# A change to a kernel

A Trainium2 kernel in Tile. Each change is traced through the code before it is run; then its result is given, and at the end why.

## The inputs

From the reference program:

~~~python
D_MODEL = 2048
BATCH = 1
SEQ = 256
DEPTH = 1
LRU_WIDTH = D_MODEL
LRU_HEADS = 16
LRU_HEAD_DIM = LRU_WIDTH // LRU_HEADS
CONV_W = 4
LRU_C = 8.0
HEAD_DIM = 128
N_Q_HEADS = 16
N_KV_HEADS = 4
GQA_GROUP = N_Q_HEADS // N_KV_HEADS
WINDOW = 128
ATTN_WIDTH = N_Q_HEADS * HEAD_DIM
KV_WIDTH = N_KV_HEADS * HEAD_DIM
N_BRANCHES = 2
C_IN = 2 * LRU_WIDTH + ATTN_WIDTH + 2 * KV_WIDTH + N_BRANCHES * D_MODEL
SPLITS = tuple(np.cumsum([LRU_WIDTH, LRU_WIDTH, ATTN_WIDTH, KV_WIDTH, KV_WIDTH]).tolist())
FFN_HIDDEN = int(math.ceil(8 * D_MODEL / 3 / 256) * 256)
N_MOD = 6
EPS = 1e-6
kernel_name = "hybrid_rglru_swa_sink_adaln_block"
_drawn_inputs = setup_inputs
def setup_inputs(seed: int = 0) -> dict:
    key = jax.random.key(seed)
    ks = jax.random.split(key, 24)
    f32 = jnp.float32
    def nrm(k, shape, scale):
        return jax.random.normal(k, shape, f32) * scale
    a0 = jax.random.uniform(ks[11], (DEPTH, LRU_WIDTH), f32, 0.9, 0.999)
    p0 = a0 ** (1.0 / LRU_C)
    lru_lambda = jnp.log(p0) - jnp.log1p(-p0)
    return {
        "x": nrm(ks[0], (BATCH, SEQ, D_MODEL), 1.0),
        "c": nrm(ks[1], (BATCH, D_MODEL), 1.0),
        "ada_w": nrm(ks[2], (DEPTH, D_MODEL, N_MOD * D_MODEL), D_MODEL ** -0.5),
        "ada_b": nrm(ks[3], (DEPTH, N_MOD * D_MODEL), 0.01),
        "norm1_g": 1.0 + nrm(ks[4], (DEPTH, D_MODEL), 0.02),
        "w_in": nrm(ks[5], (DEPTH, D_MODEL, C_IN), D_MODEL ** -0.5),
        "b_in": nrm(ks[6], (DEPTH, C_IN), 0.01),
        "conv_w": nrm(ks[7], (DEPTH, CONV_W, LRU_WIDTH), CONV_W ** -0.5),
        "conv_b": nrm(ks[8], (DEPTH, LRU_WIDTH), 0.01),
        "lru_wa": nrm(ks[9], (DEPTH, LRU_HEADS, LRU_HEAD_DIM, LRU_HEAD_DIM), LRU_HEAD_DIM ** -0.5),
        "lru_ba": nrm(ks[10], (DEPTH, LRU_WIDTH), 0.01),
        "lru_wx": nrm(ks[12], (DEPTH, LRU_HEADS, LRU_HEAD_DIM, LRU_HEAD_DIM), LRU_HEAD_DIM ** -0.5),
        "lru_bx": nrm(ks[13], (DEPTH, LRU_WIDTH), 0.01),
        "lru_lambda": lru_lambda,
        "sinks": nrm(ks[14], (DEPTH, N_Q_HEADS), 0.5),
        "w_lru_out": nrm(ks[15], (DEPTH, LRU_WIDTH, D_MODEL), LRU_WIDTH ** -0.5),
        "w_attn_out": nrm(ks[16], (DEPTH, ATTN_WIDTH, D_MODEL), ATTN_WIDTH ** -0.5),
        "w_o": nrm(ks[17], (DEPTH, D_MODEL, D_MODEL), D_MODEL ** -0.5),
        "norm2_g": 1.0 + nrm(ks[18], (DEPTH, D_MODEL), 0.02),
        "w_ffn_in": nrm(ks[19], (DEPTH, D_MODEL, 2 * FFN_HIDDEN), D_MODEL ** -0.5),
        "w_ffn_out": nrm(ks[20], (DEPTH, FFN_HIDDEN, D_MODEL), FFN_HIDDEN ** -0.5),
        "final_g": 1.0 + nrm(ks[21], (D_MODEL,), 0.02),
    }
def setup_inputs(seed=0):
    import zlib
    import numpy as np
    out = dict(_drawn_inputs(seed))
    spreads = {}
    factors = {'ada_b': 2.782,
     'norm1_g': 4.259,
     'b_in': 4.816,
     'conv_b': 5.821,
     'lru_ba': 40.35,
     'lru_bx': 27.97,
     'sinks': 7.97,
     'norm2_g': 4.583,
     'final_g': 7.701}
    for name, (base, spread) in spreads.items():
        noise = np.random.default_rng([zlib.crc32(name.encode()), seed]).standard_normal(out[name].shape)
        drawn = base * np.exp(spread * noise) if base else spread * noise
        out[name] = __import__('jax').numpy.asarray(drawn.astype(out[name].dtype))
    for name, factor in factors.items():
        out[name] = (out[name] * factor).astype(out[name].dtype)
    return out
~~~

## The kernel

This version passes the check below. Parts that the changes do not touch are left out, as marked.

~~~python
import math
from contextlib import ExitStack
import concourse.bass as bass
import concourse.tile as tile
from concourse import mybir
from concourse.masks import make_identity
from concourse._compat import with_exitstack
F32 = mybir.dt.float32
F32R = mybir.dt.float32r
AF = mybir.ActivationFunctionType
ALU = mybir.AluOpType
AX = mybir.AxisListType
PSUM = bass.MemoryType.PSUM
P = 128
D = 2048
S = 256
NK = D // P
HID = 5632
NH = HID // P
EPS = 1e-6
NEG = -1.0e30
QK = 128 ** -0.5
CH = 1024
V_C, V_N1, V_N2 = 0, 16, 32
V_BIN = 48
V_CW = V_BIN + 88
V_CB = V_CW + 64
V_BA, V_BX, V_LAM = V_CB + 16, V_CB + 32, V_CB + 48
V_ADA = V_CB + 64
V_SINK = V_ADA + 96
NV = V_SINK + 16
SL_U, SL_LG, SL_Q, SL_K, SL_V, SL_GL, SL_GA = 0, 4, 8, 12, 13, 14, 18
ADA_T = (0, 1, 2, 3, 4)
AHEAD, N_HI, N_LO, N_ADA, N_B4 = 6, 4, 3, 2, 25
N_H = 8
N_K = 1
N_WARM = (6, 15, 5)
N_WARM_2 = (2, 5)
N_PIECES, N_F, K_FIRST = 3, 4, 2
H_0 = 2.0
H_US = 0.07
AHEAD_T = 2.5
SLACK = (2.0, 2.0)
LATE = 1.0
T_START = (31.0, 33.0)
N_MADE, N_HOLD = 5, 4
N_SUM = (11, 8)
SEVEN = (6, 10, 12, 14, 18, 22, 24, 26, 30, 34)
SEVEN_1, SLAB_7, LAST_7 = (4, 6, 10, 12), 1, 2
TURNS = "--77-77-77-77-77--"
EARLY = NH - 2 * N_HOLD
ALL_M = 7
N_SPARE = 5
T_PE, T_DVE, T_ACT, T_DMA = 2.62 / 1024, 1.13 / 1024, 0.95 / 1024, 1.46 / 1024
@with_exitstack
def hybrid_layer(
    ctx: ExitStack, tc, vecs, x_t, x_r, ada_k, ada_t, ada_g, w_in, bv_row, bm_row, lru_w, w_lru, w_att, w_o,
    w_f1, w_f2a, w_f2d, w_f2b, w_f2c, fg_row, out,
):
    nc = tc.nc
    ctx.enter_context(tc.manual_schedule())
    const = ctx.enter_context(tc.tile_pool(name="const", bufs=1))
    wp = ctx.enter_context(tc.tile_pool(name="wp", bufs=1))
    bp = ctx.enter_context(tc.tile_pool(name="bp", bufs=N_B4 + N_H))
    ap_ = ctx.enter_context(tc.tile_pool(name="ap", bufs=1))
    sp = ctx.enter_context(tc.tile_pool(name="sp", bufs=2))
    ps = ctx.enter_context(tc.tile_pool(name="ps", bufs=8, space=PSUM))
    dp = ctx.enter_context(tc.tile_pool(name="dp", bufs=1, space=bass.MemoryType.DRAM))
    used = {"b4": 0, "m": 0}
    room = {"b4": N_B4 - 1, "m": 4}
    def free(b4=0, m=0):
        used["b4"] -= b4
        used["m"] -= m
    def b4(name, dt=F32, shape=(4, S)):
        used["b4"] += 1
        return bp.tile([P, *shape], dt, tag="b4", name=name)
    def h_tiles(name):
        ts = [bp.tile([P, 2, 2, S], F32R, tag="b4", name=f"{name}{i}") for i in range(N_H)]
        return [[ts[kt // 2][:, kt % 2, i, :] for i in range(2)] for kt in range(NK)]
    def sum_bank(name):
        return ps.tile([P, 512], F32, tag="bank", name=name)
    def wtile(name):
        return ps.tile([P, 2, S], F32, tag="bank", name=name)
    def mtile(name):
        used["m"] += 1
        return sum_bank(name)
    def f32(ap):
        return ap.bitcast(F32)
    def rows(t):
        return slice(t * P, (t + 1) * P)
    def early_root():
        nc.scalar.activation(sp.tile([P, 1], F32, tag="st", name="early"), eps_t, AF.Sqrt)
    vec = const.tile([P, NV], F32, name="vec")
    nc.sync.dma_start(vec, vecs)
    def load_x(name):
        ts = []
        for q in range(4):
            t = b4(f"{name}{q}")
            nc.sync.dma_start(t, x_t[:, 4 * q:4 * q + 4, :])
            ts.append(t)
        return ts
    xT = load_x("xT")
    first = [b4(f"ak{i}", F32, (NK // 2, P)) for i in range(2)]
    for i in range(2):
        nc.sync.dma_start(first[i], ada_k[i])
    ones = const.tile([P, P], F32, name="ones")
    nc.vector.memset(ones, 1.0)
    eps_t = const.tile([P, 1], F32, name="eps_t")
    nc.vector.memset(eps_t, EPS)
    ident = const.tile([P, P], F32, name="ident")
    make_identity(nc, ident)
    def keep_warm(n, of_w=False):
        warm = in_rows_of(wtile("warm")) if of_w else mtile("warm")
        for _ in range(n):
            nc.tensor.matmul(warm[:, 0:P], lhsT=ones, rhs=ones, start=True, stop=True)
        free(m=0 if of_w else 1)
    keep_warm(N_WARM[0])
    cact = const.tile([P, NK], F32, name="cact")
    nc.scalar.activation(cact, vec[:, V_C:V_C + NK], AF.Silu)
    early_root()
    crow = ap_.tile([P, D], F32, tag="pal", name="crow")
    c_ps = []
    for i in range(4):
        cs = slice(i * 512, (i + 1) * 512)
        nc.vector.tensor_tensor(
            crow[:, cs].rearrange("p (j n) -> p j n", n=P), ident.unsqueeze(1).broadcast_to([P, 4, P]),
            cact[:, 4 * i:4 * i + 4].unsqueeze(2).broadcast_to([P, 4, P]), op=ALU.mult,
        )
        c_ps.append(mtile(f"c_ps{i}"))
        nc.tensor.matmul(c_ps[i], lhsT=ones, rhs=crow[:, cs], start=True, stop=True)
    sqx = [b4(f"sqx{q}") for q in range(4)]
    def squares(q):
        for h in ((slice(0, 4),) if q < 3 else (slice(0, 2), slice(2, 4))):
            nc.scalar.activation(sqx[q][:, h, :], xT[q][:, h, :], AF.Square)
        a = sqx[q]
        for n in (2, 1):
            nc.vector.tensor_tensor(a[:, 0:n, :], a[:, 0:n, :], a[:, n:2 * n, :], op=ALU.add)
        if q in (1, 2):
            nc.vector.tensor_tensor(a[:, 0, :], a[:, 0, :], sqx[q - 1][:, 0, :], op=ALU.add)
    def c_rows(a, b):
        for i in range(a, b):
            nc.vector.tensor_copy(crow[:, i * 512:(i + 1) * 512], c_ps[i])
            free(m=1)
# ... lines 144 to 152 left out
    def sum_first(a, b):
        for k in range(a, b):
            nc.tensor.matmul(
                sc_ps, lhsT=cact[:, k:k + 1].broadcast_to([P, P]), rhs=first[k // 8][:, k % 8, :],
                start=k == 0, stop=k == NK - 1,
            )
    clock = {"pe": 0.0, "dve": 0.0, "act": 0.0, "dma": 0.0, "slack": SLACK[0]}
    def charge(dve=0.0, act=0.0):
        clock["dve"] = max(clock["dve"], clock["pe"]) + dve
        clock["act"] = max(clock["act"], clock["pe"]) + act
    def load_time(cols):
        clock["dma"] = max(clock["dma"], clock["pe"]) + cols * T_DMA
        return clock["dma"] + 2
    posts = []
    streams = []
    sides = []
    def run_posts():
        for g in list(posts):
            try:
                charge(*next(g))
            except StopIteration:
                posts.remove(g)
    class Side:
        def __init__(self, gen, most=1):
            self.gen, self.most = gen, most
            self.cost = next(gen)
        def fits(self):
            c = self.cost
            return all(n == 0 or used[k] + n <= room[k] for k, n in zip(("b4", "m"), c[2:4])) and (len(c) < 5 or c[4]())
        def advance(self, force=False):
            if self.cost is None or not (force or self.fits()):
                return False
            charge(*self.cost[:2])
            self.cost = next(self.gen, None)
            return True
        def finish_to(self, there):
            while not there():
                assert self.advance(True)
        def finish(self, meanwhile):
            while self.cost is not None:
                if not self.advance():
                    clock["pe"] += 1
                    meanwhile()
    def run_sides(end):
        for s in sides:
            for _ in range(s.most):
                if s.cost is None:
                    break
                if max(clock["dve"], clock["pe"]) + s.cost[0] > end + clock["slack"]:
                    if s.fits():
                        return
                    break
                if max(clock["act"], clock["pe"]) + s.cost[1] > end + clock["slack"] or not s.advance():
                    break
    class Item:
        def __init__(self, src, cols, mm, post=None, keep=False, weight=1, used=None, before=()):
            self.src, self.cols, self.mm, self.post, self.keep, self.weight = src, cols, mm, post, keep, weight
            self.used, self.before = slice(*(used or (0, cols))), list(before)
            self.sums = None
    items = []
    live = {}
    at = {"fill": 0, "add": 0, "load": 0, "made": 0, "hi": 0, "lo": 0}
    def do_sum(j):
        def do(i):
            if items[i].sums is not None:
                items[i].sums[j]()
                load_time(CH)
        return do
    def do_load(i):
        src, cols = items[i].src, items[i].cols
        if callable(src):
            live[i] = [None, None, None, 0.0]
            return
        raw = wp.tile([P, CH], F32, tag="raw", name=f"raw{i}", bufs=AHEAD - 1)
        cs = items[i].used
        nc.sync.dma_start(raw[:, cs], src)
        live[i] = [raw, None, None, load_time(cs.stop - cs.start)]
    def do_made(i):
        src = items[i].src
        if callable(src):
            clock["dve"] = max(clock["dve"], live[i - 1][3])
            live[i][0], t = src(i)
            charge(t, 0)
            live[i][3] = clock["dve"]
    def do_hi(i):
        cs, keep = items[i].used, items[i].keep
        if keep:
            hi = b4(f"hi{i}", F32R, (CH,))
        else:
            hi = wp.tile([P, CH], F32R, tag="hi", name=f"hi{i}", bufs=N_HI)
        nc.scalar.copy(hi[:, cs], live[i][0][:, cs])
        clock["act"] = max(clock["act"], live[i][3])
        charge(0, (cs.stop - cs.start) * T_ACT)
        live[i][1], live[i][3] = hi, clock["act"]
    def do_lo(i):
        cs, keep = items[i].used, items[i].keep
        if keep:
            lo = b4(f"lo{i}", F32R, (CH,))
        else:
            lo = wp.tile([P, CH], F32R, tag="lo", name=f"lo{i}", bufs=N_LO)
        raw, hi = live[i][0], live[i][1]
        nc.vector.tensor_tensor(lo[:, cs], raw[:, cs], f32(hi[:, cs]), op=ALU.subtract)
        clock["dve"] = max(clock["dve"], live[i][3])
        charge((cs.stop - cs.start) * T_DVE, 0)
        live[i][2], live[i][3] = lo, clock["dve"]
    def upto(what, fn, n):
        while at[what] < min(n, len(items)):
            fn(at[what])
            at[what] += 1
    def step(i):
# ... lines 263 to 268 left out
        upto("lo", do_lo, i + N_LO)
        if items[min(i + N_LO, len(items)) - 1].keep:
            run_posts()
        upto("fill", do_sum(0), i + N_SUM[0])
        upto("add", do_sum(1), i + N_SUM[1])
        for stage in it.before:
            charge(*stage())
        for h in streams:
            h.fetch()
        _, hi, lo, t = live.pop(i)
        clock["pe"] = max(clock["pe"], t)
        end = clock["pe"] + it.cols * T_PE * it.weight
        it.mm(hi, lo)
        run_sides(end)
        clock["pe"] = end
        if it.post is not None:
            posts.append(it.post())
    def in_rows_of(bank):
        return bank.rearrange("p j n -> p (j n)")
    def mm3(ps, l, r, start, stop):
        (lh, ll), (rh, rl) = l, r
        nc.tensor.matmul(ps, lhsT=lh, rhs=rh, start=start, stop=False, skip_group_check=True)
        nc.tensor.matmul(ps, lhsT=lh, rhs=rl, start=False, stop=False, skip_group_check=True)
        nc.tensor.matmul(ps, lhsT=ll, rhs=rh, start=False, stop=stop, skip_group_check=True)
    def add_slab(slab, name, act, k0, k1, post, in_rows=False, before=None, late=0):
        banks = []
        def products(a, b):
            def go(hi, lo):
                if a == k0 + late and before is not None:
                    before()
                if a == k0:
                    banks.extend(wtile(f"{name}_{k0}_{i}") for i in range(2))
                parts = [(kt, f) for kt in range(a, b) for f in range(2 if in_rows else 4)]
                if b == k1:
                    parts.sort(key=lambda p: p[1])
                for kt, f in parts:
                    first, last = kt == k0, kt == k1 - 1
                    ah, al = act(kt)
                    c0 = (kt - a) * 512
                    if in_rows:
                        w = (hi[:, c0:c0 + 512], lo[:, c0:c0 + 512])
                        mm3(banks[f].rearrange("p j n -> p (j n)"), (ah[:, rows(f)], al[:, rows(f)]), w, first, last)
                    else:
                        cs = slice(c0 + f * P, c0 + (f + 1) * P)
                        mm3(banks[f // 2][:, f % 2, :], (hi[:, cs], lo[:, cs]), (ah, al), first and f % 2 == 0, last)
            return go
        for a in range(k0, k1, 2):
            b = min(a + 2, k1)
            items.append(Item(
                slab[:, a * 512:b * 512], (b - a) * 512, products(a, b), (lambda: post(banks)) if b == k1 else None,
            ))
    SUMS = 4
    def seven(loads, block, by_k, act, bank, begin, end, post=None):
        got = {}
        where = {(k, n): (k, n * 512) if by_k else (n, k * 512) for k in range(2) for n in range(2)}
        def products(*jobs):
            def go(hi, lo):
                for a, c0, to in jobs:
                    shared = to in "pqru"
                    w = [h[:, c0:c0 + 512] for h in (hi, lo)]
                    mm3(bank(to), act(a), w, begin and shared, end and shared)
            return go
        def fill():
            x = got["x"] = wp.tile([P, CH], F32, tag="araw", name="wx", bufs=N_ADA)
            for j in range(2):
                nc.gpsimd.dma_start(x[:, j * 512:(j + 1) * 512], block(0, 1))
        def add():
            for j in range(2):
                nc.gpsimd.dma_start(got["x"][:, j * 512:(j + 1) * 512], block(j, j), accum_op=ALU.add)
        def first(i):
            return got["x"], 0
        def second(i):
            def raw(*kn):
                l, c0 = where[kn]
                return live[i - 3 + l][0][:, c0:c0 + 512]
            y = b4("wy", F32, (CH,))
            free(b4=1)
            nc.vector.tensor_tensor(y[:, 0:512], got["x"][:, 0:512], raw(1, 1), op=ALU.add)
            nc.vector.tensor_tensor(y[:, 512:], y[:, 0:512], raw(1, 0), op=ALU.add)
            return y, 1.3
        plain = ((0, (0, 0), "p"), (1, (1, 0), "00"), (6, (1, 1), "01"))
        for l in range(2):
            jobs = [(a, where[kn][1], to) for a, kn, to in plain if where[kn][0] == l]
            cs = [where[kn][1] for _, kn, _ in plain if where[kn][0] == l]
            used = (min(cs), max(cs) + 512)
            items.append(Item(
                loads[l][:, slice(*used)], CH, products(*jobs), weight=0.25 * len(jobs), used=used,
            ))
        items.append(Item(first, CH, products((3, 0, "r"), (5, 512, "u")), weight=0.5))
        items[-1].sums = fill, add
        items.append(Item(second, CH, products((4, 0, "q"), (2, 512, "10")), post, weight=0.5))
    def sums_of(to, a11, a12, a21, a22):
        s1, s2, s3, s4 = (to[:, i, :] for i in range(SUMS))
        nc.vector.tensor_tensor(s1, a21, a22, op=ALU.subtract)
        nc.vector.tensor_tensor(s3, a11, a21, op=ALU.subtract)
        nc.vector.tensor_tensor(s2, s1, a11, op=ALU.subtract)
        nc.vector.tensor_tensor(s4, a12, s2, op=ALU.add)
    modc = const.tile([P, 6, NK], F32, name="modc")
    class Halves:
        def __init__(self, srcs):
            self.srcs, self.got, self.n, self.own = srcs, [], 0, 0
            self.spare, self.limit, self.ahead = lambda: False, len(srcs), AHEAD_T
        def fetch(self):
            while self.n < min(len(self.srcs), self.limit) and clock["dma"] < clock["pe"] + self.ahead:
                if self.own < N_ADA:
                    t = wp.tile([P, CH], F32, tag="araw", name=f"aw{self.n}", bufs=N_ADA)
                    self.own += 1
                    kind = "own"
                elif self.spare():
                    t = b4(f"aw{self.n}", F32, (CH,))
                    kind = "b4"
                else:
                    return
                nc.sync.dma_start(t, self.srcs[self.n])
                self.n += 1
                self.got.append((t, kind, load_time(CH)))
        def here(self):
            return bool(self.got) and self.got[0][2] < clock["pe"] + LATE
        def take(self):
            t, kind, _ = self.got.pop(0)
            if kind == "own":
                self.own -= 1
            else:
                free(b4=1)
            return t
    cols_done = set()
    def ada_cols(todo, halves):
        yield 0, 0
        for group in todo:
            for j in range(2):
                for m, kt in group:
                    v = V_ADA + m * NK + kt
                    dst = modc[:, m, kt:kt + 1]
                    if not halves.got:
                        halves.fetch()
                    yield CH * T_DVE + 0.1, 0, 0, 0, halves.here
                    r = halves.take()
# ... lines 406 to 408 left out
                    )
                    halves.fetch()
            for m, kt in group:
                if m in (1, 4):
# ... lines 413 to 416 left out
    def hact(kt):
        while kt not in h_done:
            if not hmod.advance() and not ada.advance():
                clock["pe"] += 1
                halves.fetch()
        return h[kt]
    normed = set()
    h_done = set()
    def x_norm(kt, n):
        x = xT[kt // 4][:, kt % 4:kt % 4 + n, :]
        nc.vector.tensor_tensor(x, x, rx.unsqueeze(1).broadcast_to([P, n, S]), op=ALU.mult)
        normed.update(range(kt, kt + n))
    hx = {}
    def h_f32(kt):
        tj = hx[kt] = sp.tile([P, S], F32, tag="t2", name=f"hx{kt}")
        nc.scalar.activation(
            tj, xT[kt // 4][:, kt % 4, :], AF.Identity, bias=modc[:, 0, kt:kt + 1], scale=modc[:, 1, kt:kt + 1],
        )
    def h_low(kt):
        nc.vector.tensor_tensor(h[kt][1], hx[kt], f32(h[kt][0]), op=ALU.subtract)
        h_done.add(kt)
# ... lines 438 to 458 left out
        free(b4=4)
        make_mask()
    START = [s + g for g in range(4) for s in (SL_U, SL_LG)] + [SL_K, SL_V] + list(range(SL_Q, SL_Q + 4))
# ... lines 462 to 489 left out
    def piece_ready(i):
        def before():
            if i == N_PIECES - 1:
                sides[:0] = mix
                halves.spare = lambda: False
                clock["slack"] = SLACK[1]
        return before
    bvb = []
    def load_bias():
        bvb.append(b4("bvb", F32, (512,)))
        nc.sync.dma_start(bvb[0], bv_row.partition_broadcast(P))
    class First:
        def __init__(self, slabs):
            self.slabs, self.w, self.banks = slabs, {}, []
        def load(self, kt):
            for n, s in enumerate(self.slabs):
                if n % 2 == 0:
                    t = b4(f"wf{kt}{n}", F32, (2, 512))
                self.w[kt, n] = t[:, n % 2, :]
                nc.sync.dma_start(t[:, n % 2, :], w_in[s][:, kt * 512:(kt + 1) * 512])
# ... lines 510 to 522 left out
        def post(self, n):
            for _ in start_post(0, self.slabs[n])(self.banks[n]):
                pass
            if n > 1:
                free(m=2)
# ... lines 528 to 550 left out
    def ada_rows():
        got = Halves([ada_g[kt, :, j * CH:(j + 1) * CH] for kt in range(NK) for j in range(2)])
        got.spare = lambda: len(got.got) - got.own < N_SPARE
# ... lines 554 to 556 left out
        pa = ap_.tile([P, D], F32, tag="pal", name="pa")
# ... lines 558 to 579 left out
    nsp = const.tile([P, NK], F32, name="nsp")
    psp = const.tile([P, NK], F32, name="psp")
    def decay(_):
        lam = vec[:, V_LAM:V_LAM + NK]
        e_ = sp.tile([P, NK], F32, tag="sm", name="e_")
        z_ = sp.tile([P, NK], F32, tag="sm2", name="z_")
        w_ = sp.tile([P, NK], F32, tag="sm3", name="w_")
# ... lines 587 to 629 left out
        waiting = []
        def sigmoids():
            for ps, dst, i, vb in waiting:
                for j in range(2):
                    h = 4 * g + 2 * i + j
                    nc.scalar.activation(dst[:, 2 * i + j, :], ps[:, j, :], AF.Sigmoid, bias=vec[:, vb + h:vb + h + 1])
            waiting.clear()
            free(m=2)
# ... lines 638 to 649 left out
        free(b4=1)
# ... lines 651 to 674 left out
        free(b4=5)
# ... lines 676 to 681 left out
        free(b4=1)
        y_hi[g], y_lo[g] = yh, yl
    masks = []
    def make_mask():
        mask = sp.tile([P, 256], F32, tag="rx", name="mask", bufs=1)
        masks.append(mask)
        nc.vector.memset(mask, 0.0)
        nc.gpsimd.affine_select(
            out=mask[:, 0:P], in_=mask[:, 0:P], compare_op=ALU.is_gt, fill=NEG, base=0,
            pattern=[[1, P]], channel_multiplier=-1,
        )
        nc.gpsimd.affine_select(
            out=mask[:, P:256], in_=mask[:, P:256], compare_op=ALU.is_ge, fill=NEG, base=0,
            pattern=[[-1, P]], channel_multiplier=1,
        )
    at_hi, at_lo = {}, {}
    def attention(g):
# ... lines 699 to 703 left out
        for blk in range(2):
# ... lines 705 to 727 left out
            mx = sp.tile([P, 4], F32, tag="mx", name=f"mx{g}{blk}")
            nm = sp.tile([P, 4], F32, tag="nm", name=f"nm{g}{blk}")
            den = sp.tile([P, 4], F32, tag="den", name=f"den{g}{blk}")
            es = sp.tile([P, 4], F32, tag="es", name=f"es{g}{blk}")
# ... lines 732 to 753 left out
            for kb in range(blk + 1):
                pT = sp.tile([P, 512], F32, tag="t2", name=f"pT{g}{blk}{kb}")
# ... lines 756 to 769 left out
        free(b4=2)
        at_hi[g], at_lo[g] = oh, ol
    def mixers(todo):
        for f, g in todo:
            yield from f(g)
    gl, m_hi, m_lo = {}, {}, {}
    bias = {}
    def load_gate_bias(s):
        def before():
            bias[s] = sp.tile([P, 512], F32, tag="bm", name=f"bm{s}", bufs=1)
            nc.sync.dma_start(bias[s], bm_row[(s - SL_GL) * 512:(s - SL_GL + 1) * 512].partition_broadcast(P))
        return before
    def gate_post(s, i, to):
        def post(banks):
            dst, b = b4(f"gate{s}", F32, (2, 512)), bias.pop(s)
            for t in range(2):
                nc.vector.tensor_tensor(dst[:, t, :], in_rows_of(banks[t]), b, op=ALU.add)
            yield 1.4, 0
            nc.scalar.activation(dst, dst, AF.Sigmoid)
            to[i] = dst
            yield 0, 1.1
        return post
    def gated(banks, g):
        for t in range(2):
            nc.vector.tensor_tensor(g[:, t, :], in_rows_of(banks[t]), g[:, t, :], op=ALU.mult)
    def lru_post(s):
        def post(banks):
            if s == 3:
                free(b4=8)
                halves.spare = lambda: len(halves.got) - halves.own < N_SPARE and (
                    len(at_lo) == 4 or used["b4"] + 4 <= room["b4"]
                )
            gated(banks, gl[s])
            yield 1.4, 0
        return post
    def turned(rows_, name):
        pts = [mtile(f"{name}{i}").rearrange("p (j n) -> p j n", n=S) for i in range(2)]
        for j in range(4):
            for t in range(2):
                nc.tensor.transpose(pts[j // 2][:, j % 2, rows(t)], rows_[:, t, j * P:(j + 1) * P], ident)
        return pts
    def parts_of(pts, hi, lo):
        for i in range(2):
            nc.scalar.copy(hi[:, 2 * i:2 * i + 2, :], pts[i])
        yield 0, 1.2
        for i in range(2):
            nc.vector.tensor_tensor(lo[:, 2 * i:2 * i + 2, :], pts[i], f32(hi[:, 2 * i:2 * i + 2, :]), op=ALU.subtract)
        free(m=2)
        yield 1.4, 0
    def att_post(s):
        def post(banks):
            gated(banks, ga[s])
            yield 1.4, 0
            nc.vector.tensor_tensor(ga[s], ga[s], gl[s], op=ALU.add)
            yield 1.13, 0
            yield 0, 0
            pts = turned(ga[s], f"mt{s}")
            yield 0, 0
            mh, ml = b4(f"mh{s}", F32R), b4(f"ml{s}", F32R)
            yield from parts_of(pts, mh, ml)
            m_hi[s], m_lo[s] = mh, ml
            free(b4=2)
        return post
    def force(g):
        return any([m.advance() for m in mix])
    def of(his, los, until=None):
        def act(kt):
            g = kt // 4
            while until is not None and g not in los:
                assert until(g), (used, [x.cost for x in mix])
            while until is None and g not in los:
                run_posts()
            return his[kt // 4][:, kt % 4, :], los[kt // 4][:, kt % 4, :]
        return act
# ... lines 844 to 852 left out
    g1d = dp.tile([NK, P], F32, name="g1d")
    def gate_rows():
        while not {(2, kt) for kt in range(NK)} <= cols_done:
            ada.advance(True)
        ps = mtile("g1_ps")
        nc.tensor.transpose(ps[0:NK, 0:P], modc[:, 2, :], ident)
        row = sp.tile([P, S], F32, tag="t2", name="g1_row")
        nc.scalar.copy(row[0:NK, 0:P], ps[0:NK, 0:P])
        free(m=1)
# ... lines 862 to 869 left out
    x1d = dp.tile([S, D], F32, name="x1d")
    xr, x1T, pts = [], {}, {}
    ss2 = const.tile([P, 2, 4], F32, name="ss2")
    def load_rows(s):
        def before():
            xr.append(b4(f"xr{s}", F32, (2, 512)))
            nc.sync.dma_start(xr[s], x_r[:, s * 512:(s + 1) * 512].rearrange("(t p) n -> p t n", p=P))
            if s == 3:
                ada.finish(halves.fetch)
        return before
    def keep_rows(s):
        nc.sync.dma_start(x1d[:, s * 512:(s + 1) * 512].rearrange("(t p) n -> p t n", p=P), xr[s])
    def g1_of(s):
        return g1[s // 2][:, s % 2 * 512:(s % 2 + 1) * 512]
# ... lines 884 to 905 left out
    def hold_sides():
        clock["slack"] = -1e9
        return 0, 0
    items[-2].before.append(hold_sides)
    def turn(p, of_w=False):
        pt = wtile(f"pt{p}") if of_w else mtile(f"pt{p}").rearrange("p (j n) -> p j n", n=S)
        for j in range(2):
            for t in range(2):
                c = (2 * p + j) % 4 * P
                nc.tensor.transpose(pt[:, j, rows(t)], xr[p // 2][:, t, c:c + P], ident)
        pts[p] = (pt, 0 if of_w else 1)
    def turned_copy(p, eng):
        pt, m = pts.pop(p)
        x1T[p] = b4(f"x1T{p}", F32, (2, S))
        eng(x1T[p], pt)
        free(m=m)
    h2, h_sum = {}, {}
    def second_norm(banks):
# ... lines 924 to 937 left out
        sr = sp.tile([P, 2], F32, tag="rc", name="sr")
# ... lines 939 to 951 left out
        def scaled(p, r):
            if p in pts:
                (pt, m), x1T[p] = pts.pop(p), b4(f"x1T{p}", F32, (2, S))
            else:
                pt, m = x1T[p], 0
            for j in range(2):
                nc.vector.scalar_tensor_tensor(
                    x1T[p][:, j, :], pt[:, j, :], modc[:, 4, 2 * p + j:2 * p + j + 1], r, op0=ALU.mult, op1=ALU.mult
                )
            free(m=m)
        def high(p):
            for j in range(2):
                kt = 2 * p + j
                nc.scalar.activation(hh[kt][0], x1T[p][:, j, :], AF.Identity, bias=modc[:, 3, kt:kt + 1])
        def low(p):
            for j in range(2):
                kt = 2 * p + j
                nc.vector.scalar_tensor_tensor(
                    hh[kt][1], x1T[p][:, j, :], modc[:, 3, kt:kt + 1], f32(hh[kt][0]),
                    op0=ALU.add, op1=ALU.subtract,
                )
        def rest():
# ... lines 974 to 981 left out
            for k in SEVEN_1:
# ... lines 983 to 986 left out
                hs = sp.tile([P, 512], F32, tag="t2", name=f"hs{k}").rearrange("p (i n) -> p i n", n=P)
# ... lines 988 to 1006 left out
    def h2act(kt):
        return h2["parts"][kt]
    def gate_f_post(s):
        def post(banks):
            sg = silu[s] = b4(f"sg{s}", F32, (2, 512))
            for t in range(2):
                nc.scalar.activation(sg[:, t, :], in_rows_of(banks[t]), AF.Silu)
            yield 0, 1.3
        return post
    def up_f_post(s):
        def post(banks):
            sg = silu.pop(s)
            for t in range(2):
                nc.vector.tensor_tensor(sg[:, t, :], in_rows_of(banks[t]), sg[:, t, :], op=ALU.mult)
            yield 1.4, 0
            yield 0, 0
            pts = turned(sg, f"ft{s}_")
            yield 0, 0
            yield from f_parts(s, pts)
        return post
    def f_parts(s, pts):
        seven_ = [j for j in range(2) if 4 * s + 2 * j in SEVEN]
        if not seven_:
            fh, fl = b4(f"fh{s}", F32R), b4(f"fl{s}", F32R)
            yield from parts_of(pts, fh, fl)
            f_hi[s], f_lo[s] = fh, fl
            return
        plain_ = [j for j in range(2) if j not in seven_]
        if plain_:
            fc = b4(f"fc{s}", F32R, (2, 2, S))
            nc.scalar.copy(fc[:, 0], pts[plain_[0]])
        for j in seven_:
            fs = f_sum[4 * s + 2 * j] = b4(f"fs{s}{j}", F32, (8, P))
            nc.scalar.copy(fs[:, 0:2, :], pts[j][:, :, 0:P])
            nc.scalar.copy(fs[:, 2, :], pts[j][:, 1, P:])
        yield 0, 1.3
        if plain_:
            nc.vector.tensor_tensor(fc[:, 1], pts[plain_[0]], f32(fc[:, 0]), op=ALU.subtract)
            f_hi[s], f_lo[s] = fc[:, 0], fc[:, 1]
        for j in seven_:
            fs = f_sum[4 * s + 2 * j]
            sums_of(fs[:, 3:7, :], fs[:, 0, :], fs[:, 1, :], pts[j][:, 0, P:], fs[:, 2, :])
        free(m=2)
        yield 1.5, 0
    def add_pair(s):
        banks, v = {}, {}
        def bank(to):
            if to not in banks:
                banks[to] = sum_bank(f"f{to}_{s}")
            return banks[to]
        def plain(k, n):
            def go(hi, lo):
                for t in range(2):
                    for kt in (k, k + 1):
                        c0 = (kt - k) * 512
                        a = [h[:, rows(t)] for h in h2act(kt)]
                        mm3(bank(f"{t}{n}"), a, (hi[:, c0:c0 + 512], lo[:, c0:c0 + 512]), kt == 0, kt == NK - 1)
            return go
        def act(k):
            def of_a(a):
                if a > 2:
                    return [h_sum[k][:, h, a - 3, :] for h in range(2)]
                return [h[:, rows(a // 2)] for h in h2act(k + (a > 0))]
            return of_a
        def shared():
            for i in range(2):
                v[i] = b4(f"v{i}_{s}", F32, (2, 512))
            g, x = v[0], v[1]
            nc.scalar.copy(g[:, 0, :], banks["p"])
            yield 0, 0.6
            nc.vector.tensor_tensor(x[:, 0, :], banks["q"], g[:, 0, :], op=ALU.add)
            nc.vector.tensor_tensor(g[:, 1, :], banks["u"], x[:, 0, :], op=ALU.add)
            yield 1.3, 0
            nc.vector.tensor_tensor(x[:, 1, :], banks["r"], g[:, 1, :], op=ALU.subtract)
            nc.vector.tensor_tensor(x[:, 0, :], banks["r"], x[:, 0, :], op=ALU.subtract)
            yield 1.3, 0
        def gated_rows():
# ... lines 1084 to 1089 left out
            nc.vector.tensor_tensor(x, x, g, op=ALU.mult)
            free(b4=1)
            yield 4.0, 1.4
            yield 0, 0
            pts = turned(x, f"ft{s}_")
            free(b4=1)
            yield 0, 0
            yield from f_parts(s, pts)
        start = len(items)
        sevens = SEVEN_1 if s < 10 else SEVEN_1[:LAST_7]
        others = [k for k in range(0, NK, 2) if k not in sevens]
        for k in others[:2] + list(sevens[:2]) + others[2:3] + list(sevens[2:]) + others[3:]:
            loads = [w_f1[s + 11 * n][:, k * 512:(k + 2) * 512] for n in range(2)]
            if k in sevens:
                last = k == sevens[-1]
                seven(
                    loads, lambda j, n, k=k: w_f1[s + 11 * n][:, (k + j) * 512:(k + j + 1) * 512], False, act(k), bank,
                    k == sevens[0], last, shared if last else None,
                )
                continue
            for n in range(2):
                items.append(Item(loads[n], CH, plain(k, n), gated_rows if (k, n) == (others[-1], 1) else None))
        if s == SLAB_7:
            items[start - ALL_M].before.append(all_modulations)
    def all_modulations():
        ada_ffn.finish(streams[-1].fetch)
        return 0, 0
    for s in range(11):
        if s >= SLAB_7:
            add_pair(s)
            continue
        add_slab(w_f1[s], f"fg{s}", h2act, 0, NK, gate_f_post(s), True)
        add_slab(w_f1[11 + s], f"fu{s}", h2act, 0, NK, up_f_post(s), True)
    fact = of(f_hi, f_lo)
    fin = {}
    def last_first():
        ada_ffn.finish(streams[-1].fetch)
        for h in range(2):
            fin["fg", h] = bp.tile([P, CH], F32, tag="b4", name=f"fg{h}")
            for t in range(2):
                fin["x2", t, h] = bp.tile([P, CH], F32, tag="b4", name=f"x2{t}{h}")
        fin["ss"] = const.tile([P, 2, 5], F32, name="ss3")
    def x2_of(t, a, b):
        return fin["x2", t, a // CH][:, a % CH:(b - 1) % CH + 1]
    def fg_of(a, b):
        return fin["fg", a // CH][:, a % CH:(b - 1) % CH + 1]
    def bank(t, n):
        if (t, n) not in fin:
            fin[t, n] = sum_bank(f"pf{t}{n}")
        return fin[t, n]
    def fetch_last():
        yield 0, 0
        for h in range(2):
            cs = slice(h * CH, (h + 1) * CH)
            for t in range(2):
                nc.sync.dma_start(fin["x2", t, h], x1d[rows(t), cs])
            yield 0, 0
            nc.sync.dma_start(fin["fg", h], fg_row[cs].partition_broadcast(P))
            yield 0, 0
    def out_products(jobs, t2=(0, 1), hold=None, after=None):
        def go(hi, lo):
            if hold is not None:
                hold.extend((hi, lo, j) for j in jobs)
            if jobs[0][:2] == (0, 0):
                last_first()
                sides.append(Side(fetch_last()))
            for t in t2:
                for kt in sorted({j[0] for j in jobs}):
                    ah, al = fact(kt)
                    mine = [j for j in jobs if j[0] == kt]
                    for k, (l, w) in enumerate(((ah, hi), (ah, lo), (al, hi))):
                        for _, n, c0 in mine:
                            nc.tensor.matmul(
                                bank(t, n), lhsT=l[:, rows(t)], rhs=w[:, c0:c0 + 512], start=kt == 0 and k == 0,
                                stop=kt == (EARLY - 2 if (t, n) == (1, 3) else NH) - 1 and k == 2, skip_group_check=True,
                            )
            if after is not None:
                after()
        return go
    def seven_last(k, n, src):
        parts = {}
        def parts_high():
            hi = parts[0] = b4(f"ah{n}_{k}", F32R, (8, P))
            nc.scalar.copy(hi[:, 0:7, :], f_sum[k][:, 0:7, :])
            return 0, 0.9
        def parts_low():
            lo = parts[1] = b4(f"al{n}_{k}", F32R, (8, P))
            nc.vector.tensor_tensor(lo[:, 0:7, :], f_sum[k][:, 0:7, :], f32(parts[0][:, 0:7, :]), op=ALU.subtract)
            return 1.0, 0
        def own(to):
            if to not in "pqru":
                return bank(int(to[0]), n + int(to[1]))
            if k == SEVEN[0]:
                fin[to] = sum_bank(f"p{to}{n}")
            return fin[to]
        items[-3].before.append(parts_high)
        items[-2].before.append(parts_low)
        seven(
            (src[k], src[k + 1]), lambda j, i: src[k + j][:, i * 512:(i + 1) * 512], True,
# ... lines 1189 to 1191 left out
    def combined(n):
        v = [b4(f"v{n}{i}", F32, (2, 512)) for i in range(2)]
        pq, pqu, pqr, pqur = v[0][:, 0, :], v[0][:, 1, :], v[1][:, 0, :], v[1][:, 1, :]
        nc.scalar.copy(pq, fin["p"])
        def add(t, j, x):
            y = sp.tile([P, 512], F32, tag="t2", name=f"yv{n}{t}{j}")
            x2 = x2_of(t, (n + j) * 512, (n + j + 1) * 512)
            nc.vector.tensor_tensor(y, x, bcs[5][:, (n + j) * 512:(n + j + 1) * 512], op=ALU.mult)
            nc.vector.tensor_tensor(x2, y, x2, op=ALU.add)
        yield 0, 0.6
        add(0, 0, pq)
        nc.vector.tensor_tensor(pq, fin["q"], pq, op=ALU.add)
        yield 1.8, 0
        nc.vector.tensor_tensor(pqu, fin["u"], pq, op=ALU.add)
        nc.vector.tensor_tensor(pqr, fin["r"], pq, op=ALU.subtract)
        nc.vector.tensor_tensor(pqur, fin["r"], pqu, op=ALU.subtract)
        yield 1.8, 0
        add(0, 1, pqr)
# ... lines 1210 to 1213 left out
        free(b4=2)
# ... lines 1215 to 1217 left out
    def add_block(t, ps, c0, cols, dst=None):
        x2 = x2_of(t, c0, c0 + cols)
        y = sp.tile([P, 512], F32, tag="t2", name=f"y{t}_{c0}")[:, :cols]
        nc.vector.tensor_tensor(y, ps, bcs[5][:, c0:c0 + cols], op=ALU.mult)
        dst = x2 if dst is None else dst
        nc.vector.tensor_tensor(dst, y, x2, op=ALU.add)
        return y, dst
    def residual(t, n):
        y, x2 = add_block(t, fin[t, n], n * 512, 512)
        yield
        nc.scalar.activation(y, x2, AF.Square, accum_out=fin["ss"][:, t, n:n + 1])
    def blocks(n0, n1):
        def post():
            last = None
            for n in range(n0, n1):
                for t in range(2):
                    g = residual(t, n)
                    next(g)
                    if last is not None:
                        next(last, None)
                    last = g
                    yield 1.2, 0.7
            next(last, None)
            for t in range(2):
                for _ in range(6 * (n1 - n0 - 1)):
                    yield 0, 0
                x2 = x2_of(t, n0 * 512, n1 * 512)
                nc.vector.tensor_tensor(x2, x2, fg_of(n0 * 512, n1 * 512), op=ALU.mult)
                yield 0.6 * (n1 - n0), 0.7 * (1 - t)
        return post
    for n, src in ((0, w_f2a), (2, w_f2d)):
        kinds = {"7": iter(SEVEN), "-": iter(k for k in range(0, EARLY, 2) if k not in SEVEN)}
        turns = [next(kinds[c]) for c in TURNS]
        for k in turns + list(range(EARLY, NH if n == 0 else EARLY, 2)):
            if k in SEVEN:
                seven_last(k, n, src)
                continue
            for kt in (k, k + 1):
                items.append(Item(
                    src[kt], CH, out_products([(kt, n, 0), (kt, n + 1, 512)]), blocks(0, 2) if kt == NH - 1 else None,
                ))
    for i, k in enumerate(range(EARLY, NH, 2)):
        items.append(Item(
            w_f2b[i], CH, out_products([(k, 2, 0), (k + 1, 2, 512)]), blocks(2, 3) if k == NH - 2 else None,
        ))
    held = []
    def root(t, ss, bias):
        r = sp.tile([P, 1], F32, tag="r3", name=f"r3{t}")
        nc.scalar.activation(r, ss, AF.Sqrt, bias=bias, scale=1.0 / D)
        return r
    def finish_first():
        for _ in residual(0, 3):
            pass
        st = sp.tile([P, 1], F32, tag="st", name="st30")
        nc.vector.tensor_reduce(st, fin["ss"][:, 0, 0:4], axis=AX.X, op=ALU.add)
        r = root(0, st, eps_t)
        nc.vector.reciprocal(r, r)
        o, late = out[rows(0), :], x2_of(0, 1536, D)
        nc.scalar.activation(fin["x2", 0, 0], fin["x2", 0, 0], AF.Copy, scale=r)
        nc.sync.dma_start(o[:, :CH], fin["x2", 0, 0])
        nc.vector.scalar_tensor_tensor(late, late, r, fg_of(1536, D), op0=ALU.mult, op1=ALU.mult)
        nc.vector.tensor_scalar(x2_of(0, CH, 1536), x2_of(0, CH, 1536), r, None, op0=ALU.mult)
        nc.sync.dma_start(o[:, CH:], fin["x2", 0, 1])
    def early_rows():
        add_block(1, fin[1, 3], 3 * 512, 512)
        early_root()
        yield 1.2, 0
    def last_rows():
        for i in range(2):
            ps = fin["late", i] = wtile(f"late{i}")[:, 0, :]
            for n, (hi, lo, (kt, _, c0)) in enumerate(held):
                mm3(
                    ps, [a[:, rows(1)] for a in fact(kt)], [w[:, c0 + i * 256:c0 + (i + 1) * 256] for w in (hi, lo)],
                    n == 0, n == len(held) - 1,
                )
    def finish_last():
        ss = fin["ss"][:, 1, :]
        a, b = 1536, 1792
        y, _ = add_block(1, fin["late", 0], a, 256)
        nc.scalar.activation(y, x2_of(1, a, b), AF.Square, accum_out=ss[:, 3:4])
        z = b4("z")[:, 0, :]
        y, _ = add_block(1, fin["late", 1], b, 256, z)
        nc.scalar.activation(y, z, AF.Square, accum_out=ss[:, 4:5])
        pre = sp.tile([P, 1], F32, tag="st", name="st31")
# ... lines 1302 to 1307 left out
        for i in (0, 2, 3, 1):
            cs = slice(i * 512, (i + 1) * 512)
            x2 = x2_of(1, cs.start, cs.stop)
            if i == 0:
                nc.scalar.activation(x2, x2, AF.Copy, scale=r)
            else:
                nc.vector.tensor_scalar(x2, x2, r, None, op0=ALU.mult)
            if i == 3:
                nc.sync.dma_start(out[rows(1), CH:], fin["x2", 1, 1])
            elif i < 2:
                nc.scalar.dma_start(out[rows(1), cs], x2)
    for i, k in enumerate(range(EARLY, NH, 2)):
        items.append(Item(
            w_f2c[i], CH,
            out_products([(k, 3, 0), (k + 1, 3, 512)], (0,), held, last_rows if k == NH - 2 else None), keep=True, weight=0.5,
        ))
    todo = iter([(decay, 0)] + [(f, g) for f in (lru, attention) for g in range(4)])
    mix = [Side(mixers(todo)) for _ in range(2)]
    ada_ffn = Side(ada_rows())
    cols = [[(m, kt) for m in (1, 0) if m == 0 or kt >= N_K] for kt in range(NK)]
# ... lines 1328 to 1333 left out
    def fetch_to(n):
        halves.spare, halves.limit, halves.ahead = lambda: halves.n < n, n, 1e9
        halves.fetch()
# ... lines 1337 to 1348 left out
    rc = sp.tile([P, 2], F32, tag="rc", name="rc")
    nc.scalar.activation(rc, ssc[:, 0:2], AF.Sqrt, bias=eps_t, scale=1.0 / D)
    free(m=1)
    sum_first(NK // 2, NK)
    def until(cols):
        while not cols <= cols_done:
            ada.advance(True)
# ... lines 1356 to 1364 left out
    rx = sp.tile([P, S], F32, tag="rx", name="rx", bufs=1)
# ... lines 1366 to 1376 left out
    hx[0] = sp.tile([P, S], F32, tag="t2", name="hx0")
    nc.vector.tensor_scalar(hx[0], x0, modc[:, 0, 0:1], None, op0=ALU.add)
    normed.update((0, 1))
    free(b4=6, m=1)
    for n in range(N_F):
        begin.products(0, n)
    for _ in range(3):
# ... lines 1384 to 1421 left out
    def slabs(w):
        n = w.shape[1] // 512
        return w.reshape(NK, P, n, 512).transpose(2, 1, 0, 3).reshape(n, P, NK * 512)
    def pairs(w):
        return w.reshape(-1, 2, P, 512).transpose(0, 2, 1, 3).reshape(-1, P, CH)
# ... lines 1427 to 1449 left out
def kernel(**inputs):
# ... lines 1451 to 1454 left out
    for name, a in _layout(inputs).items():
        arrays[f"in_{name}_dram"] = a
        args.append(
            nc.dram_tensor(f"in_{name}_dram", a.shape, mybir.dt.from_np(a.dtype), kind="ExternalInput").ap()
        )
    args.append(nc.dram_tensor("out_dram", (S, D), F32, kind="ExternalOutput").ap())
# ... lines 1461 to 1465 left out
~~~

## The check

Each version is built for the chip and then run in the instruction-level simulator with its race detector on. The run must end, and the outputs must be finite and agree with the reference within bounds. A version can fail by a data race, a semaphore race, a deadlock, NaN or inf, wrong values, a read of memory that it has not written, or a refusal by the build. The simulator fills memory that was never written with NaN and refuses most reads of bytes that still belong to an earlier tile. Tile gives a tile its slot at its first write; tiles of one tag take their slots in the order in which the code first writes them, while other ready work may be reordered; a deadlock over slots is found when the kernel is built.

## Change 1, to the kernel above

~~~diff
--- before.py
+++ after.py
@@ -44,12 +44,11 @@
 LATE = 1.0
 T_START = (31.0, 33.0)
 N_MADE, N_HOLD = 5, 4
-N_SUM = (11, 8)
+N_SUM = (16, 11)
 SEVEN = (6, 10, 12, 14, 18, 22, 24, 26, 30, 34)
-SEVEN_1, SLAB_7, LAST_7 = (4, 6, 10, 12), 1, 2
+SEVEN_1, SLAB_7, LAST_7 = (4, 6, 10, 12), 1, (3, 2)
 TURNS = "--77-77-77-77-77--"
 EARLY = NH - 2 * N_HOLD
-ALL_M = 7
 N_SPARE = 5
 T_PE, T_DVE, T_ACT, T_DMA = 2.62 / 1024, 1.13 / 1024, 0.95 / 1024, 1.46 / 1024
 @with_exitstack
@@ -61,7 +60,7 @@
     ctx.enter_context(tc.manual_schedule())
     const = ctx.enter_context(tc.tile_pool(name="const", bufs=1))
     wp = ctx.enter_context(tc.tile_pool(name="wp", bufs=1))
-    bp = ctx.enter_context(tc.tile_pool(name="bp", bufs=N_B4 + N_H))
+    bp = ctx.enter_context(tc.tile_pool(name="bp", bufs=N_B4 + N_H + N_ADA))
     ap_ = ctx.enter_context(tc.tile_pool(name="ap", bufs=1))
     sp = ctx.enter_context(tc.tile_pool(name="sp", bufs=2))
     ps = ctx.enter_context(tc.tile_pool(name="ps", bufs=8, space=PSUM))
@@ -329,7 +328,7 @@
                     mm3(bank(to), act(a), w, begin and shared, end and shared)
             return go
         def fill():
-            x = got["x"] = wp.tile([P, CH], F32, tag="araw", name="wx", bufs=N_ADA)
+            x = got["x"] = bp.tile([P, CH], F32, tag="b4", name="wx")
             for j in range(2):
                 nc.gpsimd.dma_start(x[:, j * 512:(j + 1) * 512], block(0, 1))
         def add():
@@ -341,8 +340,7 @@
             def raw(*kn):
                 l, c0 = where[kn]
                 return live[i - 3 + l][0][:, c0:c0 + 512]
-            y = b4("wy", F32, (CH,))
-            free(b4=1)
+            y = bp.tile([P, CH], F32, tag="b4", name="wy")
             nc.vector.tensor_tensor(y[:, 0:512], got["x"][:, 0:512], raw(1, 1), op=ALU.add)
             nc.vector.tensor_tensor(y[:, 512:], y[:, 0:512], raw(1, 0), op=ALU.add)
             return y, 1.3
@@ -371,7 +369,7 @@
         def fetch(self):
             while self.n < min(len(self.srcs), self.limit) and clock["dma"] < clock["pe"] + self.ahead:
                 if self.own < N_ADA:
-                    t = wp.tile([P, CH], F32, tag="araw", name=f"aw{self.n}", bufs=N_ADA)
+                    t = bp.tile([P, CH], F32, tag="b4", name=f"aw{self.n}")
                     self.own += 1
                     kind = "own"
                 elif self.spare():
@@ -1096,7 +1094,7 @@
             yield 0, 0
             yield from f_parts(s, pts)
         start = len(items)
-        sevens = SEVEN_1 if s < 10 else SEVEN_1[:LAST_7]
+        sevens = SEVEN_1[:LAST_7[s - 9]] if s > 8 else SEVEN_1
         others = [k for k in range(0, NK, 2) if k not in sevens]
         for k in others[:2] + list(sevens[:2]) + others[2:3] + list(sevens[2:]) + others[3:]:
             loads = [w_f1[s + 11 * n][:, k * 512:(k + 2) * 512] for n in range(2)]
@@ -1110,7 +1108,7 @@
             for n in range(2):
                 items.append(Item(loads[n], CH, plain(k, n), gated_rows if (k, n) == (others[-1], 1) else None))
         if s == SLAB_7:
-            items[start - ALL_M].before.append(all_modulations)
+            items[start].before.append(all_modulations)
     def all_modulations():
         ada_ffn.finish(streams[-1].fetch)
         return 0, 0
@@ -1124,10 +1122,6 @@
     fin = {}
     def last_first():
         ada_ffn.finish(streams[-1].fetch)
-        for h in range(2):
-            fin["fg", h] = bp.tile([P, CH], F32, tag="b4", name=f"fg{h}")
-            for t in range(2):
-                fin["x2", t, h] = bp.tile([P, CH], F32, tag="b4", name=f"x2{t}{h}")
         fin["ss"] = const.tile([P, 2, 5], F32, name="ss3")
     def x2_of(t, a, b):
         return fin["x2", t, a // CH][:, a % CH:(b - 1) % CH + 1]
@@ -1137,22 +1131,24 @@
         if (t, n) not in fin:
             fin[t, n] = sum_bank(f"pf{t}{n}")
         return fin[t, n]
-    def fetch_last():
-        yield 0, 0
-        for h in range(2):
+    def fetch(h, *what):
+        def stage():
             cs = slice(h * CH, (h + 1) * CH)
-            for t in range(2):
-                nc.sync.dma_start(fin["x2", t, h], x1d[rows(t), cs])
-            yield 0, 0
-            nc.sync.dma_start(fin["fg", h], fg_row[cs].partition_broadcast(P))
-            yield 0, 0
+            for t in what:
+                if t == "fg":
+                    x = fin["fg", h] = bp.tile([P, CH], F32, tag="b4", name=f"fg{h}")
+                    nc.sync.dma_start(x, fg_row[cs].partition_broadcast(P))
+                else:
+                    x = fin["x2", t, h] = bp.tile([P, CH], F32, tag="b4", name=f"x2{t}{h}")
+                    nc.sync.dma_start(x, x1d[rows(t), cs])
+            return 0, 0
+        return stage
     def out_products(jobs, t2=(0, 1), hold=None, after=None):
         def go(hi, lo):
             if hold is not None:
                 hold.extend((hi, lo, j) for j in jobs)
             if jobs[0][:2] == (0, 0):
                 last_first()
-                sides.append(Side(fetch_last()))
             for t in t2:
                 for kt in sorted({j[0] for j in jobs}):
                     ah, al = fact(kt)
@@ -1239,13 +1235,14 @@
                     yield 1.2, 0.7
             next(last, None)
             for t in range(2):
-                for _ in range(6 * (n1 - n0 - 1)):
+                for _ in range((18, 6)[t] * (n1 - n0 - 1)):
                     yield 0, 0
                 x2 = x2_of(t, n0 * 512, n1 * 512)
                 nc.vector.tensor_tensor(x2, x2, fg_of(n0 * 512, n1 * 512), op=ALU.mult)
                 yield 0.6 * (n1 - n0), 0.7 * (1 - t)
         return post
     for n, src in ((0, w_f2a), (2, w_f2d)):
+        start = len(items)
         kinds = {"7": iter(SEVEN), "-": iter(k for k in range(0, EARLY, 2) if k not in SEVEN)}
         turns = [next(kinds[c]) for c in TURNS]
         for k in turns + list(range(EARLY, NH if n == 0 else EARLY, 2)):
@@ -1256,6 +1253,13 @@
                 items.append(Item(
                     src[kt], CH, out_products([(kt, n, 0), (kt, n + 1, 512)]), blocks(0, 2) if kt == NH - 1 else None,
                 ))
+        end = len(items)
+        if n == 0:
+            items[end - 12].before.append(fetch(0, 0, 1))
+        else:
+            items[start + 8].before.append(fetch(0, "fg"))
+            items[end - 14].before.append(fetch(1, 0, 1))
+            items[end - 6].before.append(fetch(1, "fg"))
     for i, k in enumerate(range(EARLY, NH, 2)):
         items.append(Item(
             w_f2b[i], CH, out_products([(k, 2, 0), (k + 1, 2, 512)]), blocks(2, 3) if k == NH - 2 else None,
~~~

### Trace

1. Hunks in order.
- `N_SUM` (11, 8) becomes (16, 11): `fill` and `add` lookahead. `LAST_7` becomes (3, 2). `ALL_M` is removed.
- `bp` bufs go from 25+8 = 33 to 35.
- `fill`: `wx` moves from tag `araw` (2 slots) to tag `b4`.
- `second`: `wy` is taken from `bp.tile` directly. The `b4()`/`free` pair goes.
- `Halves.fetch`: "own" tiles move from `araw` to `b4`.
- `sevens`: s=9 gets 3, s=10 gets 2, others 4.
- `all_modulations` runs before `items[start]` of s=1, not 7 items earlier.
- `last_first` no longer makes `fg`/`x2` tiles.
- `fetch_last` is replaced by `fetch` stages, which create and load each tile. The Side is removed.
- `blocks`: the idle yields become 18 for t=0 and 6 for t=1.
- The `fetch` stages are hung on four items.

2. SBUF space. The three `araw` uses shown are all moved, which frees 2 × 4 KiB per partition. `bp` gains 2 × 4 KiB. The net is zero on the printed lines. `ada_rows` uses `Halves`, which is the moved line. The `used` count is unchanged by `wy`, since the old pair was +1 then −1.

3. New operands. `wx` is F32 in SBUF, written by `nc.gpsimd.dma_start`, with `accum_op=ALU.add` on the same queue. The Trainium skill, DMA: Bandwidth & Descriptors, allows accumulation only from GpSimd, and warns that two DMAs on one queue are unordered. `fill` and `add` write the same slices of one tile `got["x"]`, and Tile tracks that write-after-write by tile access. In program order `upto("fill", …, i+16)` precedes `upto("add", …, i+11)`, so each item is filled five steps before its add. `got` is local to each `seven` call, so two fills in flight keep distinct names.

4. `sevens` for s=9 is (4, 6, 10) and `others` is [0, 2, 8, 12, 14]. The order is 0, 2, 4, 6, 8, 10, 12, 14. `begin` is at k=4 and `last` at k=10, which posts `shared`. Banks "00", "01", "10" start in `plain` at kt=0 and stop at kt=15. k=12 now goes by `plain`, which reads `h2act(12)` and `h2act(13)`. The s=10 slab already reads those under the same name. After k=10 come four plain items. `shared` has three yields, so it is done before `gated_rows` is posted after the last item. All k are covered once.

5. Does a fill run while `ada_ffn` still holds tiles? Slab s=0 has 16 items. In s=1, plain k=0 and k=2 give start..start+3. Seven k=4 gives start+4..+7, with `first` at start+6. The fill of item j happens once j < i+16, so at i = start−9. Before the change it was i = start−4, just after `all_modulations` at start−7, because both used `araw`. Now `wx` has its own `b4` slot, so the overlap concerns only the slot count. `wx` reads only `w_f1` in DRAM. `ada_rows` is partly left out. Its result `bcs[5]` is read in `combined` and `add_block`, long after `ada_ffn.finish` at start.

6. Are `x2` tiles written before the first read? For n=0: `TURNS` has 18 letters, 10 sevens and 8 plain, for k in 0..34. Sevens give 40 items, plain 16, and k = 36..42 give 8 more, 64 in all. The pattern ends "77--". So the last seven (k=34) occupies end−16..end−13, the plains end−12..end−9, and the tail end−8..end−1. The line posting `combined` is left out. If it is the post of the last seven, it is appended at the end of step end−13. Its first `next` runs only `nc.scalar.copy(pq, fin["p"])` and yields. The second `next` calls `x2_of(0, 0, 512)`. `fetch(0, 0, 1)` sits in `before` of end−12.

7. One or two `run_posts` calls could come before that stage. The printed one is guarded by `.keep`, which is false there, because keep items come last. The head of `step` is left out. With one call per step the first `next` is at end−12, the stage follows in the same step, and `add(0, 0, pq)` runs at end−11. `fact` calls `run_posts` only inside `it.mm`, after the `before` stages. The key exists and the DMA from `x1d` precedes the vector read in program order.

8. `fg` h=0. `blocks(0, 2)` is posted at item end−1 of n=0, which is start−1 of n=2. It has 4 residual yields, then 18 × 1 idle yields, then `fg_of(0, 1024)` on the 23rd `next`, near start+22. `fetch(0, "fg")` is at start+8, 14 steps earlier. For t=1 the read falls about 7 steps later, still within the 56 items of n=2.

9. For n=2 there are 56 items: sevens end at end−5 and plains are end−4..end−1. `fetch(1, 0, 1)` at end−14 precedes `combined(2)`, whose first `x2` read is near end−3. `blocks(2, 3)` has zero idle yields and is posted after the four `w_f2b` items, at end+3. `fetch(1, "fg")` at end−6 is well before it. `finish_first` and `early_rows` read `fin["x2", t, 1]` later still.

10. Slot pressure, the open risk. A `b4` slot is taken at first write in program order. A deadlock arises if more than 35 tiles are live where a release depends on later work. `wx` lives from i = j−15 to its last matmul at j, about 16 steps. In `add_pair` the `first` items lie at start+6, +10, +16, +20 of 24. A window of 16 holds up to 3 of them, for instance +6, +10, +20 or +10, +16, +20. In the output phase groups of "77-" span 10 items with two `first` items, so 16 steps hold up to 4. That is at most two more than the two slots gained.

11. Relief in those phases. In the output phase the old code loaded six tiles (`x2` ×4, `fg` ×2) from the first item on. Now none is live until end−12 of n=0, when all fills of n=0 are consumed. During n=2, two `x2` and from start+8 one `fg` are live, three instead of six, until end−14. The last fill of n=2 is for `first` at end−6, issued at end−21. By end−14 the remaining `wx` are those at end−10, end−6 and possibly one before, so the count falls as `x2` h=1 arrives. In `add_pair` the peak is at s=10, where the stored `f` tiles are most numerous and the fills for n=0 begin. n=0 opens with two plains, so its `first` is at +6, filled 9 items before the end of s=10. s=10 has sevens only at start+4..+11 of 20 items, so its own `wx` at +6 and +10 are nearly done by +11. Cutting s=9 to three sevens removes one more. The full live count needs `gated_rows`, `rest` and `ada_rows`, which are left out, so it cannot be formed.

12. Queue blocking. A `wx` fill on the GpSimd queue that waits for a slot holds later `add` DMAs behind it. The adds needed soonest were issued earlier in program order, since add(j) is at j−10 and the blocked fill is for a later item. A stall is therefore fatal only if no slot frees before those later adds are needed, which again is the count in step 11.

13. Weighing. No certain fault shows on the printed lines. Keys, first writes and bank flags close in steps 3, 4 and 6 to 9. The tightest read is `x2_of` in `combined(0)`, closed by `items[end - 12].before.append(fetch(0, 0, 1))` together with the first `yield 0, 0.6`. The possible fault is a slot deadlock on `b4` at build, offset by `bufs=N_B4 + N_H + N_ADA` and the later fetches. The forecast is a pass, with deadlock as the main alternative.

Verdict before the run: it passes the check (chance of passing: 62 in 100).

### Result

The version passed the check. It also gave the right result on a Trainium2 chip.

## Why change 1 passed

A near version deadlocked:

~~~text
DeadlockException: Deadlock detected!
Tile pb3_8779 (needed by I-8780, InstMatmult from kernel.py::573) is waiting for a slot of tag 'bank' of pool 'ps' (bufs=8); all of that tag's slots are held by f00_1_8574, f01_1_8599, f10_1_8581, f11_1_8606, fp_1_8684, fq_1_8736, fr_1_8716, fu_1_8720.
Tile lo306_8794 (needed by I-8795, InstTensorTensor from kernel.py::253) is waiting for a slot of tag 'lo' of pool 'wp' (bufs=3); all of that tag's slots are held by lo303_8760, lo304_8769, lo305_8783.
[cut]
~~~

From that version to this one:

~~~diff
--- before.py
+++ after.py
@@ -1108,5 +1108,5 @@
             for n in range(2):
                 items.append(Item(loads[n], CH, plain(k, n), gated_rows if (k, n) == (others[-1], 1) else None))
-        if s == SLAB_7 + 1:
+        if s == SLAB_7:
             items[start].before.append(all_modulations)
     def all_modulations():
~~~

The tightest place is PSUM tag `bank`, pool `ps`, `bufs=8`. `add_pair` fills it alone: `plain` opens "00", "10", "01", "11", and the first `seven` adds p, r, u, q. For s=1 all eight are held by start+7. They come from `sum_bank`, which does not raise `used["m"]`, so `Side.fits` does not see them.

The rule comes from the code and the message: a side must not need a bank while the slab's unfinished matmuls hold all eight, which finishing it before that point ensures. `items[start].before.append(all_modulations)` under `if s == SLAB_7:` does this. `before` stages run ahead of `it.mm`, so `ada_ffn.finish` ends before slab 1 takes its first bank. Before the change the same call stood 7 items earlier.

The near version used `SLAB_7 + 1`. There `pb3_8779` waits while `f00_1_8574`, `f01_1_8599`, `f10_1_8581`, `f11_1_8606`, `fp_1_8684`, `fq_1_8736`, `fr_1_8716` and `fu_1_8720` hold all eight slots. `pb3` likely belongs to `ada_rows`, whose lines are left out.

Under `tc.manual_schedule()` each engine issues its instructions in the order written, so the slab's remaining matmuls likely stand behind I-8780, and their banks are never released. The wait of `lo306_8794` likely follows from that stall. Placements between the two are not run.

The trace in hindsight. The trace missed the risk the near run shows. Step 5 examined the moved `all_modulations` for `b4` slots only and never counted the eight PSUM banks.

Step 2, "three `araw` uses": two are printed, `wx` and `aw`.

Step 3, "distinct names": every `fill` passes `name="wx"`. What the local `got` keeps apart is the tiles.

Step 10, "to its last matmul at j": no matmul reads `wx`; `do_hi`, `do_lo` and `second` do. "A window of 16 holds up to 3": +6, +10, +16, +20 span 15 items, so four fit.

Steps 6 to 9 recount correctly and close the `x2` and `fg` reads. Steps 6 to 9 and 11 rested in part on left-out lines, such as the one that posts `combined`. The passing build settles the open `b4` count of steps 10 to 12.

To carry over. When a change moves the point where a side stream is forced to finish, count everywhere up to the new point the slots of every tag that stream may take, PSUM `bank` included. Include tiles taken through helpers such as `sum_bank` that bypass the kernel's own `used` count.
